# A change to a kernel

A Trainium2 kernel in raw Bass. Each change is traced through the code before it is run; then its result is given, and at the end why.

## The inputs

From the reference program:

~~~python
D_MODEL = 1024
BATCH = 1
SEQ = 1024
DEPTH = 1
DEC_BATCH = 8
DEC_SEQ = 4
PAST_LEN = 256
PAGE_SIZE = 128
MIX_WIDTH = D_MODEL
ATTN_WIDTH = MIX_WIDTH // 2
REC_WIDTH = MIX_WIDTH - ATTN_WIDTH
A_HEADS = 4
A_HD = ATTN_WIDTH // (2 * A_HEADS)
A_VD = 2 * A_HD
R_HEADS = 4
R_DK = REC_WIDTH // R_HEADS
R_DV = REC_WIDTH // R_HEADS
REC_CHUNK = 64
N_BUCKETS = 32
MAX_DISTANCE = 128
D_FF = ((8 * D_MODEL // 3 + 127) // 128) * 128
CONV_W = 3
Q_BLOCK = 128
EPS = 1e-6
IN_COLS = 3 * ATTN_WIDTH + 4 * REC_WIDTH
SPLITS = [ATTN_WIDTH, 2 * ATTN_WIDTH, 3 * ATTN_WIDTH,
          3 * ATTN_WIDTH + REC_WIDTH, 3 * ATTN_WIDTH + 2 * REC_WIDTH, 3 * ATTN_WIDTH + 3 * REC_WIDTH]
kernel_name = 'hymba_diffattn_hgrn2_convglu_step'
_drawn_inputs = setup_inputs
def setup_inputs(seed: int = 0) -> dict:
    key = jax.random.key(seed)
    ks = jax.random.split(key, 24)
    n_pages = PAST_LEN // PAGE_SIZE
    used = DEC_BATCH * n_pages
    n_phys = used + max(1, used // 4)
    nrm = lambda k, s, sc: jax.random.normal(k, s, jnp.float32) * sc
    page_table = jax.random.permutation(ks[0], n_phys)[:used].reshape(DEC_BATCH, n_pages).astype(jnp.int32)
    return {
        'x_prompt': nrm(ks[1], (BATCH, SEQ, D_MODEL), 1.0),
        'x_sample': nrm(ks[2], (DEC_BATCH, DEC_SEQ, D_MODEL), 1.0),
        'cache_k': nrm(ks[3], (DEPTH, n_phys, PAGE_SIZE, A_HEADS, 2, A_HD), 1.0),
        'cache_v': nrm(ks[4], (DEPTH, n_phys, PAGE_SIZE, A_HEADS, A_VD), 1.0),
        'page_table': page_table,
        'state_hgrn': nrm(ks[5], (DEPTH, DEC_BATCH, R_HEADS, R_DK, R_DV), 0.3),
        'state_conv': nrm(ks[6], (DEPTH, DEC_BATCH, CONV_W - 1, D_FF), 1.0),
        'rel_bias': nrm(ks[7], (N_BUCKETS, A_HEADS), 0.5),
        'norm1_g': 1.0 + nrm(ks[8], (DEPTH, D_MODEL), 0.02),
        'w_in': nrm(ks[9], (DEPTH, D_MODEL, IN_COLS), D_MODEL ** -0.5),
        'qk_norm_g': 1.0 + nrm(ks[10], (DEPTH, 2, 2, A_HD), 0.02),
        'lambda_qk': nrm(ks[11], (DEPTH, 4, A_HD), 0.1),
        'subln_g': 1.0 + nrm(ks[12], (DEPTH, A_VD), 0.02),
        'hgrn_lb': nrm(ks[13], (DEPTH + 1, REC_WIDTH), 0.1),
        'hgrn_onorm_g': 1.0 + nrm(ks[14], (DEPTH, R_DV), 0.02),
        'w_out': nrm(ks[15], (DEPTH, MIX_WIDTH, D_MODEL), MIX_WIDTH ** -0.5),
        'norm2_g': 1.0 + nrm(ks[16], (DEPTH, D_MODEL), 0.02),
        'w_gate': nrm(ks[17], (DEPTH, D_MODEL, D_FF), D_MODEL ** -0.5),
        'w_up': nrm(ks[18], (DEPTH, D_MODEL, D_FF), D_MODEL ** -0.5),
        'conv_w': nrm(ks[19], (DEPTH, CONV_W, D_FF), CONV_W ** -0.5),
        'conv_b': nrm(ks[20], (DEPTH, D_FF), 0.01),
        'w_down': nrm(ks[21], (DEPTH, D_FF, D_MODEL), D_FF ** -0.5),
    }
def setup_inputs(seed=0):
    import zlib
    import numpy as np
    out = dict(_drawn_inputs(seed))
    spreads = {}
    factors = {'qk_norm_g': 2.815,
     'subln_g': 5.941,
     'hgrn_onorm_g': 7.491,
     'norm2_g': 2.835,
     'conv_b': 8.0}
    for name, (base, spread) in spreads.items():
        noise = np.random.default_rng([zlib.crc32(name.encode()), seed]).standard_normal(out[name].shape)
        drawn = base * np.exp(spread * noise) if base else spread * noise
        out[name] = __import__('jax').numpy.asarray(drawn.astype(out[name].dtype))
    for name, factor in factors.items():
        out[name] = (out[name] * factor).astype(out[name].dtype)
    return out
~~~

## The kernel

This version passes the check below. Parts that the changes do not touch are left out, as marked.

~~~python
import math
from contextlib import ExitStack
import numpy as np
import concourse.bass as bass
from concourse import mybir
F32 = mybir.dt.float32
F32R = mybir.dt.float32r
I32 = mybir.dt.int32
ALU = mybir.AluOpType
ACT = mybir.ActivationFunctionType
AX = mybir.AxisListType
P = 128
D = 1024
KC = D // P
# ... lines 15 to 18 left out
TT = T + NS
NT = T // P
NPC = 3
PW = TT // NPC
# ... lines 23 to 26 left out
FF = 2816
FC = FF // P
# ... lines 29 to 37 left out
VECTORS = {"norm1_g": (0, KC), "norm2_g": (8, KC), "conv_w": (16, 3 * FC), "conv_b": (82, FC), "qk_norm_g": (104, 2),
# ... lines 39 to 42 left out
    first, rows = VECTORS[name]
    return keep["vec"][:, first:first + rows]
def piece(n):
    return slice(n * PW, (n + 1) * PW)
# ... lines 47 to 84 left out
        nc.clear_and_free_semaphores(keep["last"])
    keep["last"], keep["sems"] = keep["sems"], []
# ... lines 87 to 96 left out
        last = nc.tensor.matmul(out, wlo[:, k, :], hi[:, k, :], start=False, stop=(k == chunks - 1))
# ... lines 98 to 138 left out
BATCH = 3
# ... lines 140 to 146 left out
def trunk(nc, io, keep, room, at):
    with ExitStack() as ctx:
# ... lines 149 to 172 left out
        SQK, LNK = part(SQK_AT, TT), part(LNK_AT, TT)
# ... lines 174 to 238 left out
        rb_ready, hf_ready, hi_ready, lo_ready = keep["rb_ready"], keep["hf_ready"], keep["hi_ready"], keep["lo_ready"]
# ... lines 240 to 242 left out
        ms_ready = sem("ms_ready")
# ... lines 244 to 304 left out
        with nc.Block() as block:
            @block.sync
            def _(sp):
# ... lines 308 to 313 left out
                def store_x(b):
                    cols = slice(BATCH * P * b, min(BATCH * P * (b + 1), TT))
# ... lines 316 to 478 left out
            def _(pe):
                mm = nc.tensor.matmul
# ... lines 481 to 881 left out
            def _(act):
# ... lines 883 to 898 left out
                def squared(h, i, n, dst):
# ... lines 900 to 903 left out
                    squares = SQK if (h, i) == (0, 1) else S1
# ... lines 905 to 912 left out
                def inverse(h, i):
                    act.wait_ge(qk_ln, sums_of(h, i, NPC - 1) + 1)
                    dst = LNK if (h, i) == (0, 1) else S2
                    a(dst, dst, ACT.Exp, scale=-0.5).then_inc(qk_rb, 1)
# ... lines 917 to 940 left out
                def attention_inverse(h):
# ... lines 942 to 945 left out
                    for half in range(2):
                        u = SA_USE + half
                        act.wait_ge(rec_ready[u % 2], rec_use(h, u))
                        a(S2[:, 512 * half:512 * half + 512], rec[u % 2], ACT.Ln, bias=keep["eps"][:, 0:1], scale=1.0 / P).then_inc(rec_free[u % 2], 1)
                    act.wait_ge(rec_free[(SA_USE + 1) % 2], rec_use(h, SA_USE + 1))
                    act.wait_ge(rec_free[SA_USE % 2], rec_use(h, SA_USE))
                    a(S2[:, 0:T], S2[:, 0:T], ACT.Exp, scale=-0.5).then_inc(arb_ready, 1)
# ... lines 953 to 960 left out
                def output_log(h, n):
# ... lines 962 to 965 left out
                    a(S2[:, piece(n)], rec[u % 2][:, 0:PW], ACT.Ln, bias=keep["eps"][:, 0:1], scale=1.0 / P).then_inc(rec_free[u % 2], 1)
                def output_inverse(h):
                    for u in (SR_USE + 1, SR_USE + 2):
                        act.wait_ge(rec_free[u % 2], rec_use(h, u))
                    a(S2, S2, ACT.Exp, scale=-0.5).then_inc(rrb_ready, 1)
# ... lines 971 to 975 left out
                def sample_exponentials(g):
                    act.wait_ge(smx_ready, g + 1)
                    a(sc[:, g, :], sc[:, g, :], ACT.Exp, bias=snm[:, g:g + 1], accum_out=ssum[:, g:g + 1]).then_inc(sx_ready, 1)
# ... lines 979 to 986 left out
                def level(h, l):
# ... lines 988 to 990 left out
                    a(xl, xl, ACT.Exp).then_inc(ex_ready, 1)
                def attention(h):
# ... lines 993 to 1034 left out
                    a(S1, S1, ACT.Ln).then_inc(lf_ready, 1)
# ... lines 1036 to 1040 left out
                    a(S1, B, ACT.Exp).then_inc(eb_ready, 1)
# ... lines 1042 to 1046 left out
                    a(S2, S2, ACT.Exp).then_inc(ek_ready, 1)
# ... lines 1048 to 1104 left out
                def token_norms(b):
                    whole = BATCH if b < NPC - 1 else BATCH - 1
                    cols = rx[:, BATCH * b:BATCH * b + whole]
# ... lines 1108 to 1113 left out
                def token_high(n, k):
                    j = n * KC + k
                    act.wait_ge(hf_ready, j + 1)
                    a(hh[:, k, piece(n)], hf[:, j % NPC, :], ACT.Copy).then_inc(hi_ready, 1)
# ... lines 1118 to 1182 left out
            def _(dve):
                v = nc.vector
                link = keep["dve_chain"].of(dve)
                def scale(h, i, z):
# ... lines 1187 to 1189 left out
                def weight_low(ck):
                    s = slot_of(ck)
                    dve.wait_ge(whi_ready, ck + 1)
                    v.tensor_tensor(wlo[s][:, :, :], raw[s][:, :, :], whi[s][:, :, :].bitcast(F32), ALU.subtract).then_inc(w_ready, 1)
# ... lines 1194 to 1201 left out
                def maxima(h, i):
                    n0, n1 = max(0, i - 1) * P, (i + 1) * P
                    w = n1 - n0
                    bias = keep["bias"][:, h:h + 1, 2 * P - w:2 * P].broadcast_to([P, 2, w])
# ... lines 1206 to 1250 left out
                            last = v.tensor_tensor_scan(B[:, t:t + w], keep["ones"][:, 0:w], S1[:, t:t + w], 0.0, ALU.mult, ALU.add)
# ... lines 1252 to 1494 left out
                def token_inverse(b):
                    whole = BATCH if b < NPC - 1 else BATCH - 1
                    cols = rx[:, BATCH * b:BATCH * b + whole]
# ... lines 1498 to 1502 left out
                def token_scales(b):
                    cols = slice(BATCH * P * b, min(BATCH * P * (b + 1), TT))
                    dve.wait_ge(ms_ready, b + 1)
                    v.tensor_copy(rb0[:, cols], xms[:, 0:cols.stop - cols.start]).then_inc(rb_ready, 1)
                    dve.wait_ge(rb_ready, b + 1)
# ... lines 1508 to 1516 left out
                def token_low(n, k):
                    j = n * KC + k
                    dve.wait_ge(hi_ready, j + 1)
                    v.tensor_tensor(hl[:, k, piece(n)], hf[:, j % NPC, :], hh[:, k, piece(n)].bitcast(F32), ALU.subtract).then_inc(lo_ready, 1)
# ... lines 1521 to 1598 left out
GROUPS = FC // G2
HF = TT // 2
ZW = HF // 2
KH = KC // 2
# ... lines 1603 to 1611 left out
STAGES = 4
# ... lines 1613 to 1622 left out
X_STEPS = [(name, j) for name in ("B11", "B21", "T3", "T2", "T1", "B22", "T4") for j in range(4)]
X_ITEMS = ("B11", "B21", "T2", "T1", "T3", "B22", "T4")
X_FIRST = {name: X_STEPS.index((name, 0)) for name in X_ITEMS}
# ... lines 1626 to 1634 left out
def b_use(r, f, j):
    return KH * (FC * r + f) + j + 1
def tail(nc, io, keep, room, at):
    with ExitStack() as ctx:
# ... lines 1639 to 1641 left out
        oh = [at(f"o_hi{n}", [P, KC, PW], HH_AT + n * O_PIECE, F32R) for n in range(NPC)]
        ol = [at(f"o_lo{n}", [P, KC, PW], HH_AT + n * O_PIECE + KC * PW, F32R) for n in range(NPC)]
        OA, OR = room[:, OA_AT:OA_AT + T], room[:, OR_AT:OR_AT + TT]
        acc = room[:, ACC_AT:ACC_AT + KC * TT].rearrange("p (k t) -> p k t", k=KC)
        OS, total, raw, o_first = keep["OS"], keep["total"], keep["m_raw"], keep["o_first"]
        sq = [at(f"f_sq{j}", [P, PW], -DEAD + j * PW)[:, :] for j in range(2)]
        rs = at("f_rs", [P, 2, H, NS], SMALL_AT)
        araw = [at(f"f_raw{b}", [P, G2, KC, P], RAW_AT + b * G2 * D) for b in range(2)]
# ... lines 1650 to 1655 left out
        B11, B21, B22, T2, T1 = halves("f_b11", B11_AT), halves("f_b21", B21_AT), halves("f_b22", B22_AT), halves("f_t2", T2_AT), halves("f_t1", T1_AT)
        late = at("f_t34", [P, KC, TT], ACC_AT, F32R)
        left, right = slice(0, HF), slice(HF, TT)
# ... lines 1659 to 1662 left out
        operands = [B11, B21, T2, T1, T3, B22, T4]
# ... lines 1664 to 1674 left out
        acts = [[at(f"f_ahi{f}", [P, PW], B11_AT + 2 * PW * f, F32R), at(f"f_alo{f}", [P, PW], B11_AT + 2 * PW * f + PW, F32R)] for f in range(FC)]
        stage = [at(f"f_stage{s}", [P, PW], B11_AT + 2 * PW * FC + s * PW) for s in range(STAGES)]
        ybuf = [at(f"f_y{s}", [P, 4 * P], PV_AT + 4 * P * s) for s in range(YBUFS)]
        gp = [ps(f"f_gp{n}", [P, 512]) for n in range(NPC)]
# ... lines 1679 to 1684 stand in the diff
            return (araw[b][:, 0, 0:KH, :], araw[b][:, 0, KH:KC, :], asum[1][:, :, :], asum[0][:, :, :], araw[b][:, 1, 0:KH, :], asum[2][:, :, :],
                    araw[b][:, 1, KH:KC, :])[i]
        def x_step(name, j):
            hi, lo = {"B11": B11, "B21": B21, "T2": T2, "T1": T1, "T3": T3, "B22": B22, "T4": T4}[name]
            src, scale = {"B11": (acc[:, j, left], g2[:, j:j + 1]), "B21": (acc[:, KH + j, left], g2[:, KH + j:KH + j + 1]),
                          "T2": (t2f[:, j, :], None), "T1": (t1f[:, j, :], None), "T3": (acc[:, j, left], None),
                          "B22": (acc[:, KH + j, right], g2[:, KH + j:KH + j + 1]), "T4": (acc[:, KH + j, left], None)}[name]
            return hi[:, j, :], lo[:, j, :], src, scale
# ... lines 1693 to 1697 left out
        m_ready, m_free = sem("m_ready"), sem("m_free")
        srm_ready, sln_ready, srb_ready, orn_ready = sem("srm_ready"), sem("sln_ready"), sem("srb_ready"), sem("orn_ready")
        part_ready, low_ready = sem("part_ready"), sem("low_ready")
        o_in = keep["o_in"]
        osq_ready, oms_ready, orb_ready, on_ready = sem("osq_ready"), sem("oms_ready"), sem("orb_ready"), sem("osn_ready")
        ohi_ready, olo_ready = sem("ohi_ready"), sem("olo_ready")
        rsq_ready, total_ready = sem("rsq_ready"), sem("total_ready")
        ms_ready, ln_ready, rb_ready = sem("f_ms_ready"), sem("f_ln_ready"), sem("f_rb_ready")
# ... lines 1706 to 1708 left out
        xh_ready, xl_ready = sem("xh_ready"), sem("xl_ready")
# ... lines 1710 to 1720 left out
        st_in = [sem(f"st_in{s}") for s in range(STAGES)]
        th_ready, tl_ready, b_ready = sem("th_ready"), sem("tl_ready"), sem("f_b_ready")
# ... lines 1723 to 1731 left out
        new = slice(T, TT)
# ... lines 1733 to 1736 left out
        with nc.Block() as block:
            @block.sync
            def _(sp):
                def residual(n):
                    sp.dma_start(acc[:, :, piece(n)], io["x_d"][:, :, piece(n)]).then_inc(x_back[n], 16)
                def staged(n):
                    w = T - n * PW if n == NPC - 1 else PW
                    sp.dma_start(acc[:, 0:H - 1, n * PW:n * PW + w], io["o_d"][0:H - 1, :, n * PW:n * PW + w].rearrange("h p t -> p h t")).then_inc(o_in[n], 16)
                    sp.dma_start(acc[:, H:2 * H - 1, piece(n)], io["o_d"][H:2 * H - 1, :, piece(n)].rearrange("h p t -> p h t")).then_inc(o_in[n], 16)
# ... lines 1746 to 1748 left out
                def keep_residual(n, first, end):
                    sp.wait_ge(m_free, n * KC + end)
                    s = n if n < NPC - 1 else n + first // KH
                    sp.dma_start(io["x_d"][:, first:end, piece(n)], acc[:, first:end, piece(n)]).then_inc(res_stored[s], 16)
# ... lines 1753 to 1766 left out
                def acts_in(n, f):
                    a = FC * n + f
                    if a >= STAGES:
                        sp.wait_ge(tl_ready, a - STAGES + 1)
                    sp.dma_start(stage[a % STAGES][:, :], io["a_d"][f, :, piece(n)]).then_inc(st_in[a % STAGES], 16)
                def residual_back(n):
                    for s in ((n,) if n < NPC - 1 else (n, n + 1)):
                        sp.wait_ge(res_stored[s], 16 * (KH if n == NPC - 1 else 1))
                    sp.dma_start(acc[:, :, piece(n)], io["x_d"][:, :, piece(n)]).then_inc(r_in[n], 16)
# ... lines 1776 to 1802 left out
                sp.wait_ge(m_ready, 2 * KC + 1)
                weights(0, 0)
                sp.wait_ge(m_ready, 2 * KC + 2)
# ... lines 1806 to 1808 left out
                def group(g, first, last):
                    sp.wait_ge(aw_ready, g * (2 * ITEMS) + ITEMS)
                    if last:
                        for q in range(4):
                            down_weights(q)
                    else:
                        weights(g + 1, 0)
                    if not first:
                        products(g - 1)
                    if not last:
                        sp.wait_ge(sc_ready, g + 1)
                        states(g + 1)
                    sp.wait_ge(aw_ready, g * (2 * ITEMS) + 2 * ITEMS)
                    if last:
                        for q in range(4, 8):
                            down_weights(q)
                    else:
                        weights(g + 1, 1)
# ... lines 1827 to 1842 left out
                products(GROUPS - 1)
# ... lines 1844 to 1846 left out
                for q in range(7, B_QUADS):
                    r, f = divmod(q, FC)
                    if q + 8 < B_QUADS:
                        down_weights(q + 8)
                    if r == 0 and q + 5 < FC:
                        if q + 5 == FC - 2:
                            sp.wait_ge(p_stored, 16 * GROUPS)
# ... lines 1854 to 1864 left out
            def _(pool):
                tt = nc.gpsimd.tensor_tensor
                nc.gpsimd.memset(scr[:, :], 0.0).then_inc(w_ready, 2)
                for d in range(2, KC):
                    if d > 2:
                        pool.wait_ge(mhi_ready, d - 2)
                    tt(olo[d], raw[:, d % 3, :, :], ohi[d].bitcast(F32), ALU.subtract).then_inc(w_ready, 1)
                def sums(m, g, b):
# ... lines 1873 to 1881 left out
                    tt(s2, s1, a11, ALU.subtract).then_inc(s_made, 1)
                    tt(a21, a11, a21, ALU.subtract).then_inc(s_made, 1)
                    pool.wait_ge(s_made, m * 4 + 2)
                    tt(s4, a12, s2, ALU.subtract).then_inc(s_made, 1)
                def lows(m, b):
                    for i in range(ITEMS):
                        pool.wait_ge(ah_ready, m * ITEMS + (i + 1))
                        tt(qlo[i][:, :, :], source(b, i), qhi[i][:, :, :].bitcast(F32), ALU.subtract).then_inc(aw_ready, 1)
                def down_low(q):
                    pool.wait_ge(ah_ready, A_QUADS + q + 1)
                    tt(qlo[q % ITEMS][:, :, :], braw[q % 8][:, :, :], qhi[q % ITEMS][:, :, :].bitcast(F32), ALU.subtract).then_inc(aw_ready, 1)
# ... lines 1893 to 1898 stand in the diff
                    for b in range(2):
                        sums(g * 2 + b, g, b)
                        lows(g * 2 + b, b)
# ... lines 1902 to 1904 left out
            def _(pe):
                mm = nc.tensor.matmul
                def triple(out, wh, wl, xh, xl, first, last, goes_on=False):
                    mm(out, wh, xh, start=first, stop=False, skip_group_check=goes_on)
                    mm(out, wh, xl, start=False, stop=False, skip_group_check=goes_on)
                    return mm(out, wl, xh, start=False, stop=last, skip_group_check=goes_on)
                def product(n, d, chunks, first, last):
                    out = up[(n * KC + d) % NPC][:, 0:PW]
# ... lines 1913 to 1917 left out
                def mixed(n, d):
# ... lines 1919 to 1927 left out
                    product(n, d, O_ORDER, True, True).then_inc(m_ready, 1)
                def mixed_first():
                    for d in range(NPC):
                        pe.wait_ge(w_ready, d + 1)
                        product(0, d, O_ORDER[:-1], True, False)
                    for d in range(NPC):
# ... lines 1934 to 1940 stand in the diff
                mm(oms[:, 0:H * NS], keep["ones"][:, :], rs[:, 0, :, :].rearrange("p h t -> p (h t)"), start=True, stop=True).then_inc(oms_ready, 1)
# ... lines 1942 to 1950 stand in the diff
                    if not first:
                        pe.wait_ge(go_ready, g)
                    nc.tensor.transpose(dn[0][:, 0:P], scr[:, :], keep["ident"][:, :]).then_inc(sc_ready, 1)
                def new_gates(g, first):
                    pe.wait_ge(g36_ready, g + 1)
                    if not first:
                        pe.wait_ge(co_ready, g)
                    nc.tensor.transpose(dn[1][0:2 + 2 * NB, 0:P], g36[:, 0, :], keep["ident"][:, :])
                    nc.tensor.transpose(dn[1][0:2 + 2 * NB, P:2 * P], g36[:, 1, :], keep["ident"][:, :]).then_inc(lg_ready, 1)
                def bank_free(m, g, b, i, z, first):
# ... lines 1961 to 1966 left out
                            pe.wait_ge(c21u_ready, g * 2 + (z - 1))
                        else:
                            pe.wait_ge(c21g_ready, g * 2 + (z + 1))
                    if i == 2:
                        pe.wait_ge(p1_ready, m * 2 + (z + 1))
                    if i == 0 and first:
                        pe.wait_ge(ln_ready, 2)
                    if i == 3 and first:
                        pe.wait_ge(ln_ready, NPC)
                    if i == 3 and not first:
                        pe.wait_ge(c12_ready, m * 2 + (z - 1))
                    if i == 4:
                        pe.wait_ge(v_ready, m * 2 + (z + 1))
                    if i == 5:
                        pe.wait_ge(w5_ready, m * 2 + (z + 1))
                    if i == 6:
                        pe.wait_ge(c22_ready, m * 2 + (z + 1))
                def matrix(m, g, b, first):
                    for i in range(ITEMS):
                        pe.wait_ge(aw_ready, m * ITEMS + (i + 1))
                        if first and i <= 1:
                            pe.wait_ge(xl_ready, KH * (i + 1))
                        hi, lo = operands[i]
                        fresh = i in (0, 1, 3)
                        for z in range(2):
                            bank_free(m, g, b, i, z, first)
                            cols = slice(z * ZW, (z + 1) * ZW)
                            for k in range(KH):
                                if first and i >= 2 and z == 0:
                                    pe.wait_ge(xl_ready, X_FIRST[X_ITEMS[i]] + k + 1)
                                ins = triple(bank(b, ROLES[i], z)[:, 0:ZW], qhi[i][:, k, :], qlo[i][:, k, :], hi[:, k, cols], lo[:, k, cols],
                                             fresh and k == 0, k == KH - 1, not fresh)
                            ins.then_inc(p_ready, 1)
                            if first and i == 0 and z == 1:
                                squares(NPC - 1)
                        if b == 0 and i == 2:
                            old_gates(g, first)
                        if b == 1 and i == 4:
                            new_gates(g, first_group(g))
                def first_group(g):
                    return isinstance(g, int) and g == 0
                matrix(0, 0, 0, True)
                matrix(1, 0, 1, False)
                with pe.Fori(1, GROUPS) as g:
# ... lines 2011 to 2029 left out
                for q in range(B_QUADS):
                    r, f = divmod(q, FC)
# ... lines 2032 to 2035 left out
                    if r % 2 == 0:
                        pe.wait_ge(tl_ready, FC * n + f + 1)
                    if q == 0:
                        pe.wait_ge(go_ready, GROUPS)
                        pe.wait_ge(co_ready, GROUPS)
                        pe.wait_ge(c11_ready, 2 * MATS)
                    if r == 1 and f == 0:
                        pe.wait_ge(c12_ready, 2 * MATS)
                        pe.wait_ge(c21u_ready, 2 * GROUPS)
# ... lines 2045 to 2047 left out
                    for j in range(KH):
                        triple(sets[r % 2][j][:, 0:PW], qhi[q % ITEMS][:, j, :], qlo[q % ITEMS][:, j, :], acts[f][0][:, :], acts[f][1][:, :],
                               f == 0, f == FC - 1).then_inc(b_ready, 1)
# ... lines 2051 to 2053 left out
            def _(act):
# ... lines 2055 to 2060 left out
                def square(n, d):
                    j = n * KC + d
                    act.wait_ge(m_free, j + 1)
# ... lines 2064 to 2074 stand in the diff
                    if k == H - 1:
                        return OA[:, cols], w
                    if k == 2 * H - 1:
                        return OR[:, cols], w
                    return (o_first[:, O_ORDER.index(k), :] if n == 0 else acc[:, k, cols]), w
# ... lines 2080 to 2088 left out
                def x_high(i):
                    name, j = X_STEPS[i]
                    if name == "B11":
                        act.wait_ge(m_free, KC + j + 1)
                    elif name == "B21":
                        act.wait_ge(m_free, 2 * KC)
                    elif name == "T3":
                        act.wait_ge(t3_ready, j + 1)
                        act.wait_ge(res_stored[1], 16)
                        act.wait_ge(res_stored[2], 16 * KH)
                    elif name == "T2":
                        act.wait_ge(t2_ready, j + 1)
                        act.wait_ge(m_ready, NPC * KC)
                    elif name == "T4":
                        act.wait_ge(t4_ready, j + 1)
                        act.wait_ge(xl_ready, X_FIRST["B22"] + j + 1)
                        act.wait_ge(res_stored[3], 16 * KH)
                    hi, lo, src, scale = x_step(name, j)
                    if scale is None:
                        a(hi, src, ACT.Copy).then_inc(xh_ready, 1)
                    else:
                        a(hi, src, ACT.Identity, scale=scale).then_inc(xh_ready, 1)
                def scale_t1(j):
                    act.wait_ge(t1_ready, j + 1)
                    a(t1f[:, j, :], t1f[:, j, :], ACT.Identity, scale=g2[:, j:j + 1]).then_inc(t1_scaled, 1)
# ... lines 2114 to 2116 left out
                for n in range(NPC):
                    act.wait_ge(srm_ready, n + 1)
                    a(total[:, piece(n)], gp[n][:, 0:PW], ACT.Ln, bias=keep["eps"][:, 0:1], scale=1.0 / P).then_inc(sln_ready, 1)
                act.wait_ge(oms_ready, 1)
                a(rs[:, 1, :, :], oms[:, 0:H * NS].rearrange("p (h t) -> p h t", h=H), ACT.Ln, bias=keep["eps"][:, 0:1], scale=1.0 / P).then_inc(orb_ready, 1)
                act.wait_ge(sln_ready, NPC)
                for n in range(NPC):
                    a(total[:, piece(n)], total[:, piece(n)], ACT.Exp, scale=-0.5).then_inc(srb_ready, 1)
                act.wait_ge(orb_ready, 1)
                a(rs[:, 1, :, :], rs[:, 1, :, :], ACT.Exp, scale=-0.5).then_inc(orb_ready, 1)
# ... lines 2127 to 2135 left out
                for n in range(NPC):
                    for d in range(KC):
# ... lines 2138 to 2142 left out
                        if n == 1 and d == 0:
                            act.wait_ge(on_ready, 1)
                            a(oh[NPC - 1][:, 0:H, T - 2 * PW:PW], OS[:, :, :], ACT.Copy).then_inc(ohi_ready, 1)
                        for i in X_SLOTS.get((n, d), ()):
# ... lines 2147 to 2157 stand in the diff
                    act.wait_ge(*((p_ready, p_use(MATS - 1, q, 1)) if q < ITEMS else (b_ready, KH * (q - ITEMS + 1))))
                    a(qhi[q % ITEMS][:, :, :], braw[q % 8][:, :, :], ACT.Copy).then_inc(ah_ready, 1)
                def act_high(n, f):
                    s = FC * n + f
                    act.wait_ge(st_in[s % STAGES], 16 * (s // STAGES + 1))
# ... lines 2163 to 2166 left out
                    a(acts[f][0][:, :], stage[s % STAGES][:, :], ACT.Copy).then_inc(th_ready, 1)
                def copies(m, g, b, i, first, last):
                    role = ROLES[i]
                    for z in range(2):
                        act.wait_ge(p_ready, m * UNITS + (2 * i + z + 1))
                        src = bank(b, role, z)[:, 0:ZW]
                        if i == 0:
                            if not first:
                                act.wait_ge(c22_ready, m * 2 + (z - 1))
                            a(pw[:, z, :], src, ACT.Copy).then_inc(p1_ready, 1)
                        elif i == 2:
                            if not first:
                                act.wait_ge(c12_ready, m * 2 + (z - 1))
                            a(pv[:, z, :], src, ACT.Copy).then_inc(v_ready, 1)
                        elif i == 3:
                            act.wait_ge(c11_ready, m * 2 + (z + 1))
                            a(pw[:, z, :], src, ACT.Copy).then_inc(w5_ready, 1)
                def next_quad(m, g, b, i, last):
                    if last:
                        down_high(i)
                    else:
                        quad_high(m + 1, 1 - b, i, ((g + b) * 32 + 32, m * UNITS + (2 * i + 2)))
                def old_gates(g, first):
# ... lines 2190 to 2192 left out
                    a(gsm[:, :, :, 0:2], dn[0][:, 0:G2 * 2 * NB].rearrange("p (c b j) -> p c b j", c=G2, j=2), ACT.Copy).then_inc(go_ready, 1)
# ... lines 2194 to 2196 left out
                def newest_tap(g, c, first):
                    w = keep["vec"][:, bass.ds(g * G2 + (VECTORS["conv_w"][0] + 2 * FC + c), 1)]
                    bias = keep["vec"][:, bass.ds(g * G2 + (VECTORS["conv_b"][0] + c), 1)]
# ... lines 2200 to 2203 left out
                    a(conv[:, c, :], gate[c][:, 2:2 + TT], ACT.Identity, bias=bias, scale=w).then_inc(cf_ready, 1)
                def new_gates(g, first):
# ... lines 2206 to 2208 left out
                    a(cout[:, :, :], dn[1][0:2 + 2 * NB, 0:G2 * P].rearrange("r (c f) -> r c f", c=G2), ACT.Copy).then_inc(co_ready, 1)
# ... lines 2210 to 2216 left out
                def gate_matrix(m, g, first):
                    if first:
                        for i in range(11, 16):
                            x_high(i)
                    copies(m, g, 0, 0, first, False)
# ... lines 2222 to 2234 stand in the diff
                    if first:
                        for i in range(24, 28):
                            x_high(i)
                    next_quad(m, g, 0, 4, False)
                    sample_gates(g, 1)
                    next_quad(m, g, 0, 5, False)
                    sample_gates(g, 0), newest_tap(g, 0, first)
                    next_quad(m, g, 0, 6, False)
                def up_matrix(m, g, first, last):
                    newest_tap(g, 1, first)
                    copies(m, g, 1, 0, False, last), next_quad(m, g, 1, 0, last)
                    next_quad(m, g, 1, 1, last)
                    silu(g, 0)
                    copies(m, g, 1, 2, False, last), next_quad(m, g, 1, 2, last)
                    copies(m, g, 1, 3, False, last), next_quad(m, g, 1, 3, last)
                    silu(g, 1)
                    next_quad(m, g, 1, 4, last)
# ... lines 2252 to 2254 left out
                    next_quad(m, g, 1, 5, last)
                    if last:
                        act_high(0, 2), act_high(0, 3)
                    next_quad(m, g, 1, 6, last)
# ... lines 2259 to 2262 left out
                with act.Fori(1, GROUPS - 1) as g:
                    gate_matrix(g * 2, g, False)
                    up_matrix(g * 2 + 1, g, False, False)
                gate_matrix(MATS - 2, GROUPS - 1, False)
                up_matrix(MATS - 1, GROUPS - 1, False, True)
                def turned(r, t):
# ... lines 2269 to 2271 left out
                    if y == 0:
                        act.wait_ge(p_stored, 16 * GROUPS)
# ... lines 2274 to 2277 left out
                for q in range(B_QUADS):
                    r, f = divmod(q, FC)
# ... lines 2280 to 2283 left out
                    if r == 0 and q + 6 < FC:
# ... lines 2285 to 2289 left out
                act.wait_ge(conv_stored, 64 * GROUPS)
            @block.vector
            def _(dve):
                v = nc.vector
                link = keep["dve_chain"].of(dve)
                def add(n, d):
# ... lines 2296 to 2298 left out
                    dve.wait_ge(m_ready, j + 1)
                    v.tensor_tensor(acc[:, d, piece(n)], acc[:, d, piece(n)], up[j % NPC][:, 0:PW], ALU.add).then_inc(m_free, 1)
                def sum_up(n, d):
                    j = n * KC + d
                    dve.wait_ge(rsq_ready, j + 1)
                    if d == 0:
                        v.tensor_copy(total[:, piece(n)], sq[j % 2]).then_inc(total_ready, 1)
                    else:
                        dve.wait_ge(total_ready, j)
                        v.tensor_tensor(total[:, piece(n)], total[:, piece(n)], sq[j % 2], ALU.add).then_inc(total_ready, 1)
                def make_t1(j):
                    dve.wait_ge(m_free, 2 * KC + j + 1)
                    v.tensor_tensor(t1f[:, j, :], acc[:, j, right], acc[:, j, left], ALU.subtract).then_inc(t1_ready, 1)
                def make_t2(j):
                    dve.wait_ge(m_free, 2 * KC + KH + j + 1)
                    dve.wait_ge(t1_scaled, j + 1)
                    v.scalar_tensor_tensor(t2f[:, j, :], acc[:, KH + j, right], g2[:, KH + j:KH + j + 1], t1f[:, j, :], ALU.mult, ALU.subtract).then_inc(t2_ready, 1)
# ... lines 2316 to 2323 left out
                def x_low(i):
                    name, j = X_STEPS[i]
                    dve.wait_ge(xh_ready, i + 1)
                    hi, lo, src, scale = x_step(name, j)
                    if scale is None:
                        v.tensor_tensor(lo, src, hi.bitcast(F32), ALU.subtract).then_inc(xl_ready, 1)
                    else:
                        v.scalar_tensor_tensor(lo, src, scale, hi.bitcast(F32), ALU.mult, ALU.subtract).then_inc(xl_ready, 1)
                def part_low(i):
                    n, k = O_SPLITS[i]
                    w = T - n * PW if n == NPC - 1 and k < H else PW
                    cols = slice(n * PW, n * PW + w)
# ... lines 2336 to 2342 left out
                    v.tensor_tensor(ol[n][:, k, 0:w], src, oh[n][:, k, 0:w].bitcast(F32), ALU.subtract).then_inc(low_ready, 1)
# ... lines 2344 to 2346 left out
                for n in range(NPC):
                    dve.wait_ge(srb_ready, n + 1)
                    v.tensor_tensor(OR[:, piece(n)], OR[:, piece(n)], total[:, piece(n)], ALU.mult).then_inc(orn_ready, 1)
                part_low(KC - 1)
                dve.wait_ge(orb_ready, 2)
                v.scalar_tensor_tensor(OS[:, :, :], OS[:, :, :], vector(keep, "subln_g"), rs[:, 1, :, :], ALU.mult, ALU.mult).then_inc(on_ready, 1)
                for n in range(NPC):
                    for d in range(KC):
# ... lines 2355 to 2361 left out
                        if n == 1 and d == 1:
                            dve.wait_ge(ohi_ready, 1)
                            v.tensor_tensor(ol[NPC - 1][:, 0:H, T - 2 * PW:PW], OS[:, :, :], oh[NPC - 1][:, 0:H, T - 2 * PW:PW].bitcast(F32), ALU.subtract).then_inc(olo_ready, 1)
# ... lines 2365 to 2398 left out
                def convolve(g, c, link):
                    def w(j):
                        return keep["vec"][:, bass.ds(g * G2 + (VECTORS["conv_w"][0] + j * FC + c), 1)]
# ... lines 2402 to 2406 left out
                    link(v.scalar_tensor_tensor(old, few[:, :, 1:1 + TS], w(1), old, ALU.mult, ALU.add))
                    v.scalar_tensor_tensor(out, src[:, 0:T], w(0), out, ALU.mult, ALU.add)
                    v.scalar_tensor_tensor(old, few[:, :, 0:TS], w(0), old, ALU.mult, ALU.add).then_inc(cv_ready, 1)
# ... lines 2410 to 2416 stand in the diff
                    if first:
                        for i in range(20, 24):
                            x_low(i)
                        for j in range(KH):
# ... lines 2421 to 2427 stand in the diff
                    c12(m, 0, gates[0])
                    dve.wait_ge(c12_ready, m * 2 + 2)
                    v.tensor_tensor(gates[0], gates[0], total[:, :], ALU.mult).then_inc(gr_ready, 1)
                    for z in range(2):
                        cols = slice(z * ZW, (z + 1) * ZW)
                        dve.wait_ge(p_ready, m * UNITS + (12 + z + 1))
                        v.tensor_tensor(gates[1][:, cols], bank(0, "a", z)[:, 0:ZW], total[:, cols], ALU.mult).then_inc(c21g_ready, 1)
                    last_gates(g, first)
                    convolve(g, 0, link)
                    if not first:
                        dve.wait_ge(p_stored, g * 16)
                    c11(m + 1, 1, u[:, 0, :])
                    convolve(g, 1, link)
                    by_root(g, 0)
                    c22(m + 1, 1, u[:, 1, :])
                    by_root(g, 1)
                    dve.wait_ge(cr_ready, g * 2 + 2)
                    dve.wait_ge(c22_ready, m * 2 + 4)
                    v.tensor_tensor(u[:, 1, right], u[:, 1, right], conv[:, 1, right], ALU.mult)
# ... lines 2447 to 2452 stand in the diff
                        v.tensor_tensor(u[:, 1, cols], bank(1, "a", z)[:, 0:ZW], conv[:, 1, cols], ALU.mult).then_inc(c21u_ready, 1)
# ... lines 2454 to 2464 stand in the diff
                        dve.wait_ge(r_in[n], 16)
# ... lines 2466 to 2472 stand in the diff
                        evict(r, j)
                    if r % 2 == 0 and r < ROUNDS - 2:
                        for f in range(FC):
                            act_low(r // 2 + 1, f)
# ... lines 2477 to 2526 left out
OUTPUTS = [("y_prompt", (1, T, D)), ("y_sample", (NB, TS, D)), ("k_prompt", (T, H, P)), ("v_prompt", (T, H, P)),
# ... lines 2528 to 2542 left out
        keep = {n: sb(n, shape, dt) for n, shape, dt in (
            ("ident", [P, P], F32), ("ones", [P, P], F32), ("eps", [P, 1], F32), ("slmask", [NS, SLEVELS, NS], I32), ("rowmask", [NS, NB], F32), ("rowsel", [P, 2], F32), ("bias_room", [P, TT + 8], F32), ("far", [P, H], F32),
            ("lam", [P, 2], F32), ("lb0", [P, H], F32), ("lb1", [P, H], F32),
            ("vec", [P, NVEC], F32), ("OS", [P, H, NS], F32))}
# ... lines 2547 to 2565 left out
        def at(name, shape, first, dt=F32):
# ... lines 2567 to 2584 left out
~~~

## The check

Each version is built for the chip and then run in the instruction-level simulator with its race detector on. The run must end, and the outputs must be finite and agree with the reference within bounds. A version can fail by a data race, a semaphore race, a deadlock, NaN or inf, wrong values, a read of memory that it has not written, or a refusal by the build. The simulator fills memory that was never written with NaN and refuses most reads of bytes that still belong to an earlier tile.

## Change 1, to the kernel above

~~~diff
--- before.py
+++ after.py
@@ -1679,6 +1679,7 @@
         up = [ps(f"f_up{n}", [P, 512]) for n in range(NPC)]
         dn = [ps(f"f_dn{n}", [P, 512]) for n in range(2)]
         oms = dn[1]
+        root_bank = [gp[0], dn[1], gp[2]]
         pairs = {"a": gp[0:2], "b": [gp[2], up[0]], "c": up[1:3]}
         sets = [[dn[0], dn[1], gp[0], gp[1]], [gp[2], up[0], up[1], up[2]]]
         def source(b, i):
@@ -1893,6 +1894,7 @@
                 pool.wait_ge(m_ready, 2 * KC + 3)
                 sums(0, 0, 0)
                 lows(0, 0)
+                pool.wait_ge(xl_ready, X_FIRST["T1"] + KH)
                 sums(1, 0, 1)
                 lows(1, 1)
                 with pool.Fori(1, GROUPS) as g:
@@ -1934,7 +1936,7 @@
                         product(0, d, O_ORDER[-1:], False, True).then_inc(m_ready, 1)
                 def squares(n):
                     pe.wait_ge(total_ready, KC * (n + 1))
-                    mm(gp[n][:, 0:PW], keep["ones"][:, :], total[:, piece(n)], start=True, stop=True).then_inc(ms_ready, 1)
+                    mm(root_bank[n][:, 0:PW], keep["ones"][:, :], total[:, piece(n)], start=True, stop=True).then_inc(ms_ready, 1)
                 for n in range(NPC):
                     mm(gp[n][:, 0:PW], keep["ones"][:, :], total[:, piece(n)], start=True, stop=True).then_inc(srm_ready, 1)
                 pe.wait_ge(osq_ready, 1)
@@ -1942,9 +1944,12 @@
                 mixed_first()
                 for n in range(NPC):
                     for d in range(NPC if n == 0 else 0, KC):
-                        if n == 2 and d == 3:
-                            pe.wait_ge(sln_ready, NPC)
-                            squares(0), squares(1)
+                        if n and d == 3:
+                            if n == 1:
+                                pe.wait_ge(sln_ready, NPC)
+                            else:
+                                pe.wait_ge(orb_ready, 1)
+                            squares(n - 1)
                         mixed(n, d)
                 def old_gates(g, first):
                     pe.wait_ge(scr_in, g * 32 + 32)
@@ -2064,11 +2069,12 @@
                     if j >= 2:
                         act.wait_ge(total_ready, j - 1)
                     a(sq[j % 2], acc[:, d, piece(n)], ACT.Square).then_inc(rsq_ready, 1)
-                def inverse(n):
+                def log_of(n):
                     act.wait_ge(ms_ready, n + 1)
-                    a(total[:, piece(n)], gp[n][:, 0:PW], ACT.Ln, bias=keep["eps"][:, 0:1], scale=1.0 / D).then_inc(ln_ready, 1)
-                    act.wait_ge(ln_ready, n + 1)
-                    a(total[:, piece(n)], total[:, piece(n)], ACT.Exp, scale=-0.5).then_inc(rb_ready, 1)
+                    a(total[:, piece(n)], root_bank[n][:, 0:PW], ACT.Ln, bias=keep["eps"][:, 0:1], scale=1.0 / D).then_inc(ln_ready, 1)
+                def root(cols):
+                    act.wait_ge(ln_ready, 1 if cols.start == 0 else NPC)
+                    a(total[:, cols], total[:, cols], ACT.Exp, scale=-0.5).then_inc(rb_ready, 1)
                 def part_source(n, k):
                     w = T - n * PW if n == NPC - 1 and k < H else PW
                     cols = slice(n * PW, n * PW + w)
@@ -2147,11 +2153,11 @@
                             x_high(i)
                         if n == 2 and d < KH:
                             scale_t1(d)
-                        if n == 2 and d == 4:
-                            inverse(0), inverse(1)
-                        if n == 2 and d >= 4:
-                            for i in {4: (0, 1), 5: (2, 3), 6: (4, 5), 7: (6,)}[d]:
-                                act.wait_ge(m_ready, 2 * KC + min(d, 7))
+                        if n == 1 and d == 5:
+                            log_of(0), root(slice(0, PW))
+                        if n == 2 and 3 <= d < 7:
+                            for i in {3: (0, 1), 4: (2, 3), 5: (4, 5), 6: (6,)}[d]:
+                                act.wait_ge(m_ready, 2 * KC + min(d + 1, 7))
                                 quad_high(0, 0, i, (32, None))
                 def down_high(q):
                     act.wait_ge(braw_in[q % 8], 16 * (q // 8 + 1))
@@ -2222,13 +2228,13 @@
                     if first:
                         for i in range(16, 20):
                             x_high(i)
-                        inverse(NPC - 1)
+                        for i in range(20, 24):
+                            x_high(i)
                     next_quad(m, g, 0, 0, False)
                     next_quad(m, g, 0, 1, False)
                     copies(m, g, 0, 2, first, False)
                     if first:
-                        for i in range(20, 24):
-                            x_high(i)
+                        log_of(1), log_of(2), root(slice(PW, TT))
                     next_quad(m, g, 0, 2, False)
                     old_gates(g, first)
                     copies(m, g, 0, 3, first, False), next_quad(m, g, 0, 3, False)
@@ -2410,7 +2416,11 @@
                 def by_root(g, c):
                     dve.wait_ge(silu_ready, g * 2 + (c + 1))
                     v.tensor_tensor(conv[:, c, :], conv[:, c, :], total[:, :], ALU.mult).then_inc(cr_ready, 1)
-                def group(g, first, link):
+                def act_low(n, f):
+                    s = FC * n + f
+                    dve.wait_ge(th_ready, s + 1)
+                    v.tensor_tensor(acts[f][1][:, :], stage[s % STAGES][:, :], acts[f][0][:, :].bitcast(F32), ALU.subtract).then_inc(tl_ready, 1)
+                def group(g, first, link, last=False):
                     m = g * 2
                     gates = [gate[c][:, 2:2 + TT] for c in range(G2)]
                     c11(m, 0, gates[0])
@@ -2421,7 +2431,7 @@
                             make_t4(j)
                         for i in range(24, 28):
                             x_low(i)
-                        dve.wait_ge(rb_ready, NPC)
+                        dve.wait_ge(rb_ready, 2)
                     c22(m, 0, gates[1])
                     dve.wait_ge(c22_ready, m * 2 + 2)
                     v.tensor_tensor(gates[1][:, right], gates[1][:, right], total[:, right], ALU.mult).then_inc(gr_ready, 1)
@@ -2447,6 +2457,8 @@
                     c12(m + 1, 1, u[:, 0, :])
                     dve.wait_ge(c12_ready, m * 2 + 4)
                     v.tensor_tensor(u[:, 0, :], u[:, 0, :], conv[:, 0, :], ALU.mult)
+                    if last:
+                        act_low(0, 0), act_low(0, 1)
                     for z in range(2):
                         dve.wait_ge(p_ready, m * UNITS + (UNITS + 12 + z + 1))
                         cols = slice(z * ZW, (z + 1) * ZW)
@@ -2454,11 +2466,7 @@
                 group(0, True, link)
                 with link.loop(GROUPS - 2, 2) as g1:
                     group(g1 + 1, False, link)
-                group(GROUPS - 1, False, link)
-                def act_low(n, f):
-                    s = FC * n + f
-                    dve.wait_ge(th_ready, s + 1)
-                    v.tensor_tensor(acts[f][1][:, :], stage[s % STAGES][:, :], acts[f][0][:, :].bitcast(F32), ALU.subtract).then_inc(tl_ready, 1)
+                group(GROUPS - 1, False, link, True)
                 def evict(r, j):
                     n, h = divmod(r, 2)
                     if j == 0 and h == 0:
@@ -2466,7 +2474,7 @@
                     dve.wait_ge(b_ready, b_use(r, FC - 1, j))
                     d = KH * h + j
                     v.tensor_tensor(acc[:, d, piece(n)], acc[:, d, piece(n)], sets[r % 2][j][:, 0:PW], ALU.add).then_inc(be_ready, 1)
-                for f in range(FC):
+                for f in range(2, FC):
                     act_low(0, f)
                 for r in range(ROUNDS):
                     for j in range(KH):
~~~

### Trace

1. Hunks in order.
 - `root_bank = [gp[0], dn[1], gp[2]]`: a new name over PSUM banks; piece 1 of the sum of squares moves from `gp[1]` to `dn[1]`, which is also `oms`.
 - Pool: new `pool.wait_ge(xl_ready, X_FIRST["T1"] + KH)` before `sums(1, 0, 1)`.
 - PE `squares(n)`: writes `root_bank[n]`, increments `ms_ready`.
 - PE loop: `squares(0)` at n=1, d=3 behind `sln_ready`; `squares(1)` at n=2, d=3 behind `orb_ready`.
 - ACT: `inverse(n)` splits into `log_of(n)` (`ln_ready`) and `root(cols)` (`rb_ready`).
 - ACT loop: `log_of(0), root(slice(0, PW))` at n=1, d=5; first quads at d=3..6 rather than 4..7.
 - ACT `gate_matrix`: `inverse(NPC - 1)` goes; x_high 20..23 come earlier; `log_of(1), log_of(2), root(slice(PW, TT))` follow `copies(m, g, 0, 2, ...)`.
 - DVE: `act_low` moves up, `group` gains `last`, the `rb_ready` wait becomes 2, `act_low(0, 0)` and `act_low(0, 1)` run in the last group, and the later loop starts at 2.

2. Banks. Does `squares(1)` overwrite `dn[1]` while the sample statistic is still there? The statistic is written by `mm(oms[:, 0:H * NS], ...)` and read by ACT's Ln, which does `.then_inc(orb_ready, 1)`. PE now waits `orb_ready` 1 before `squares(1)`. That increment follows the read, so the overwrite is ordered. `squares(0)` writes `gp[0]` after `sln_ready` 3, which follows all three Ln reads of `gp`. `squares(2)` writes `gp[2]`, covered by the same wait. A matmul of PW columns (at most 512) fits a bank, and PSUM is a legal source for ACT.

3. Does `new_gates` overwrite `dn[1]` before `log_of(1)` reads it? With first true there is no `co_ready` wait, but it runs at b=1, i=4 of matrix 1. In program order PE has by then passed `if i == 3 and first: pe.wait_ge(ln_ready, NPC)` in matrix 0. `ln_ready` 3 comes after `log_of(2)`, itself after `log_of(1)`. ACT is strict FIFO per the Trainium skill's TensorE page, and both increments come from ACT. That read is closed.

4. `total`. `squares(0)` waits `total_ready` 8; `log_of(0)` waits `ms_ready` 1 and only then overwrites `total[:, piece(0)]`, which PE has finished reading. `root(slice(0, PW))` waits `ln_ready` 1. `root(slice(PW, TT))` waits `ln_ready` 3, and PW..TT is pieces 1 and 2. `rb_ready` gets one increment from each root call, two in all, so DVE's wait for 2 matches. The counts close.

5. Who else waits on `ln_ready`? `bank_free` has two waits, neither in the diff:
 `if i == 0 and first: pe.wait_ge(ln_ready, 2)`
 `if i == 3 and first: pe.wait_ge(ln_ready, NPC)`.
 In the version before, `inverse(0), inverse(1)` ran at n=2, d=4, so `ln_ready` was 2 before ACT entered `gate_matrix`. Now only `log_of(0)` runs in that loop, so `ln_ready` is 1 on leaving it. Where does the second increment come from?

6. Walk ACT in the first `gate_matrix` (m=0, g=0, first true):
 - x_high 11..15;
 - `copies(m, g, 0, 0, first, False)`, which for z=0 does `act.wait_ge(p_ready, m * UNITS + (2 * i + z + 1))`, that is `p_ready` 1;
 - x_high 16..19, then 20..23;
 - `next_quad` 0 and 1;
 - `copies(m, g, 0, 2, ...)`, which waits `p_ready` 5;
 - only then `log_of(1)`, which would make `ln_ready` 2.

7. Walk PE in `matrix(0, 0, 0, True)`. At i=0 it waits `aw_ready` 1 and `xl_ready` 4, then at z=0 calls `bank_free(0, 0, 0, 0, 0, True)`. That waits `ln_ready` 2. The first `ins.then_inc(p_ready, 1)` comes after that call and the matmuls of item 0. So `p_ready` stays 0 while PE waits.

8. Could anything break that ring? `p_ready` is incremented in `matrix` alone among the printed lines, and ACT needs it at 1 before passing `copies`. `ln_ready` is incremented in `log_of` alone among the printed lines. ACT's stream is in order, so `log_of(1)` cannot overtake the earlier wait. Nor can PE skip its wait: the test takes i=0 and first=True, which `matrix(0, 0, 0, True)` passes literally. Some lines at the top of `bank_free` are left out, but the printed `if i == 0` stands at the outer level of its body beside `if i == 2` and `if i == 4`. PE waits for `ln_ready` 2; ACT waits for `p_ready` 1. Neither moves.

9. Is the i=3 wait consistent? It needs `ln_ready` 3, after `copies` for item 2, whose product precedes item 3. `log_of(2)` needs `ms_ready` 3 from `squares(NPC - 1)`, issued after item 0, z=1. This one would be satisfiable. Only the threshold at i=0 conflicts with the new placement.

10. Remaining places. Pool's new wait is 16 + 4 = 20 (`T1` starts at step 16 of `X_STEPS`). Those lows need x_high 16..19, which ACT issues after `copies` item 0. Pool has already issued all of `lows(0, 0)`, so this wait adds no cycle of its own, though it stays unmet once ACT stops.

11. The quads: d=3 waits `m_ready` 16 + min(4, 7) = 20, as d=4 did before; d=6 waits 23. The thresholds per item are unchanged. Reaching 20 needs `mixed(2, 3)`, after `squares(1)` with `total_ready` 16. The ACT line issuing the squares is left out, so that order is not fully checked.

12. `act_low(0, 0)` and `act_low(0, 1)` wait `th_ready` 1 and 2 inside the last group; f=2.. follow, so `tl_ready` still counts in order. ACT's `act_high(0, 0)` and `act_high(0, 1)` calls stand in left-out lines. This lies far beyond the stop in step 8.

13. Weighing. The bank sharing, the split roots and the `rb_ready` counts hold up. The stop at the first item of the first matrix occurs on every schedule, since it is a cycle between two in-order streams: PE on `ln_ready` 2, ACT on `p_ready` 1. No earlier certain fault appears in the printed lines. The forecast is a deadlock.

Verdict before the run: it deadlocks (chance of passing: 3 in 100).

### Result

The version deadlocked.

~~~text
DeadlockException: Deadlock detected!
simulate(): machine quiescent with 54 timeline(s) still parked — deadlock:
  core 0 I-12140: parked on SemWait { wait: SyncWait { sync_type: semaphore, id: 136, ant_name: Some("f_p_ready"), wait_mode: sem_ge_imm, wait_value: Some(1), wait_reg: None }, receive_overhead_ns: 8 }
  core 0 I-13475: parked on SemWait { wait: SyncWait { sync_type: semaphore, id: 129, ant_name: Some("xh_ready"), wait_mode: sem_ge_imm, wait_value: Some(17), wait_reg: None }, receive_overhead_ns: 7 }
[cut]
~~~

## Trying a fix

Step 7, with steps 5, 6 and 8, found this fault. Semaphore `f_p_ready` at value 1 is ACT's wait in `copies` of item 0; `xh_ready` at 17 is DVE's `x_low(16)`, held up behind ACT. `root_bank` leaves only `gp[0]` for item 0 to await, so its threshold is 1.

~~~diff
--- before.py
+++ after.py
@@ -1976,5 +1976,5 @@
                         pe.wait_ge(p1_ready, m * 2 + (z + 1))
                     if i == 0 and first:
-                        pe.wait_ge(ln_ready, 2)
+                        pe.wait_ge(ln_ready, 1)
                     if i == 3 and first:
                         pe.wait_ge(ln_ready, NPC)
~~~

`log_of(0)` supplies `ln_ready` 1 before `gate_matrix`, so PE can issue item 0. It frees `gp[0]`; `gp[1]` was last read before `sln_ready` 3, which PE already awaited. Item 3 keeps `NPC` for `gp[2]`, and `squares(2)` precedes it. Later `ln_ready` increments follow in ACT order. The remaining risk is storage shared in left-out lines, above all by the earlier `x_high` steps 20 to 23, which no longer follow item 2. That risk is moderate. Chance of passing: 77 in 100.

The patched version passed the check.

The pass confirms that threshold 1 ends the ring and that the check finds no race in item 0's banks or in the earlier `x_high` steps 20 to 23; the patched version was not run on a chip. The patch cures the fault and gives up no part of the change. That item 0 awaits just `gp[0]` of the `root_bank` entries rests on left-out `ROLES`, which the try did not say. No other printed wait needs mending.

## Why change 1 failed

The rule comes from the code: two in-order streams each wait for an increment that stands later in the other. What protected these lines before the change was that `inverse(0), inverse(1)` ran at n=2, d=4 and supplied both increments before `gate_matrix`.

A chip would hang too (not run): the Trainium skill's page on hangs lists unsatisfiable semaphore waits as a cause.

The trace in hindsight. The forecast of a deadlock was right, and steps 5 to 8 decided it. Step 9, that the item 3 wait could be met, is borne out by the patched version, which keeps that wait and passes. So is the second half of step 10, that Pool's new wait adds no cycle of its own. Steps 11 and 12 rested partly on left-out lines and say so; the patched version ran through those places without a fault.

To carry over. When a change moves a producer of a counted semaphore later in one engine's stream, recount every unchanged wait on that semaphore, and check that what the producer now stands behind does not need anything that the waiting engine issues only after its wait.
